# A change to a kernel

A Trainium2 kernel in raw Bass. Each change is traced through the code before it is run; then its result is given, and at the end why.

## The inputs

From the reference program:

~~~python
D_MODEL = 1024
BATCH = 1
SEQ = 256
DEPTH = 2
GRID_W = 64
CTX_LEN = 256
N_MOD = 6
NORM_EPS = 1e-6
ROPE_BASE = 10000.0
Q_BLOCK = 128
MLA_HEADS = 8
MLA_HEAD_DIM = D_MODEL // 16
MLA_ROPE_DIM = D_MODEL // 32
MLA_Q_RANK = 3 * D_MODEL // 8
MLA_KV_RANK = D_MODEL // 4
MLA_W = MLA_HEADS * MLA_HEAD_DIM
DIFF_HEADS = 4
DIFF_HEAD_DIM = D_MODEL // 16
DIFF_W = DIFF_HEADS * 2 * DIFF_HEAD_DIM
MIX_W = MLA_W + DIFF_W
IN_SIZES = (MLA_Q_RANK, MLA_KV_RANK, MLA_ROPE_DIM, DIFF_W, DIFF_W, DIFF_W)
IN_SPLITS = (384, 640, 672, 1184, 1696)
PROJ_W = 2208
PEER_HEADS = 8
PEER_TOPK = 16
N_KEYS = 128
N_EXPERTS = N_KEYS * N_KEYS
PEER_KEY_DIM = D_MODEL // 4
PEER_KEY_HALF = PEER_KEY_DIM // 2
PEER_CHUNK = 128
kernel_name = 'hybrid_mla_diffattn_peer_dit'
_drawn_inputs = setup_inputs
def setup_inputs(seed: int = 0) -> dict:
    key = jax.random.key(seed)
    ks = jax.random.split(key, 23)
    nrm = jax.random.normal
    f32 = jnp.float32
    L, D = DEPTH, D_MODEL
    def w(k, shape, fan_in):
        return nrm(k, shape, f32) * (fan_in ** -0.5)
    def gain(k, shape):
        return 1.0 + 0.02 * nrm(k, shape, f32)
    return dict(
        x=nrm(ks[0], (BATCH, SEQ, D), f32),
        c=nrm(ks[1], (BATCH, D), f32),
        ctx=nrm(ks[2], (BATCH, CTX_LEN, D), f32),
        c_ctx=nrm(ks[3], (D,), f32),
        norm_attn_g=gain(ks[4], (L, D)),
        norm_ffn_g=gain(ks[5], (L, D)),
        w_ada=0.5 * w(ks[6], (L, D, N_MOD * D), D),
        b_ada=0.01 * nrm(ks[7], (L, N_MOD * D), f32),
        w_in=w(ks[8], (L, D, PROJ_W), D),
        mla_q_norm_g=gain(ks[9], (L, MLA_Q_RANK)),
        mla_wq_up=w(ks[10], (L, MLA_Q_RANK, MLA_HEADS * MLA_HEAD_DIM), MLA_Q_RANK),
        mla_wq_rope=w(ks[11], (L, MLA_Q_RANK, MLA_HEADS * MLA_ROPE_DIM), MLA_Q_RANK),
        mla_kv_norm_g=gain(ks[12], (L, MLA_KV_RANK)),
        mla_wk_up=w(ks[13], (L, MLA_KV_RANK, MLA_W), MLA_KV_RANK),
        mla_wv_up=w(ks[14], (L, MLA_KV_RANK, MLA_W), MLA_KV_RANK),
        diff_lambda=0.1 * nrm(ks[15], (L, 4, DIFF_HEAD_DIM), f32),
        diff_subnorm_g=gain(ks[16], (L, 2 * DIFF_HEAD_DIM)),
        w_out=w(ks[17], (L, MIX_W, D), MIX_W),
        peer_wq=w(ks[18], (L, D, PEER_HEADS * PEER_KEY_DIM), D),
        peer_subkeys=w(ks[19], (L, 2, N_KEYS, PEER_KEY_HALF), PEER_KEY_HALF),
        peer_u=w(ks[20], (L, N_EXPERTS, D), D),
        peer_v=0.5 * nrm(ks[21], (L, N_EXPERTS, D), f32),
        final_norm_g=gain(ks[22], (D,)),
    )
def setup_inputs(seed=0):
    import zlib
    import numpy as np
    out = dict(_drawn_inputs(seed))
    spreads = {}
    factors = {'norm_attn_g': 6.419,
     'norm_ffn_g': 3.151,
     'b_ada': 2.713,
     'mla_q_norm_g': 8.0,
     'mla_wq_rope': 2.784,
     'mla_kv_norm_g': 8.0,
     'diff_lambda': 6.64,
     'diff_subnorm_g': 5.899,
     'final_norm_g': 2.818}
    for name, (base, spread) in spreads.items():
        noise = np.random.default_rng([zlib.crc32(name.encode()), seed]).standard_normal(out[name].shape)
        drawn = base * np.exp(spread * noise) if base else spread * noise
        out[name] = __import__('jax').numpy.asarray(drawn.astype(out[name].dtype))
    for name, factor in factors.items():
        out[name] = (out[name] * factor).astype(out[name].dtype)
    return out
~~~

## The kernel

This version passes the check below. Parts that the changes do not touch are left out, as marked.

~~~python
import math
from contextlib import ExitStack
import concourse.bass as bass
from concourse import mybir
F32 = mybir.dt.float32
U32 = mybir.dt.uint32
ALU = mybir.AluOpType
ACT = mybir.ActivationFunctionType
AX_X = mybir.AxisListType.X
P = 128
D = 1024
KD = D // P
DEPTH = 2
TILES = 4
EPS = 1e-6
QR, KVR, RD = 384, 256, 32
MH, MD = 8, 64
MQ = MD + RD
DH, DD = 4, 64
PH, TOPK, NK = 8, 16, 128
# ... lines 21 to 24 left out
WSLOTS = 5
KP = 2
HP, HW = 4, 256
GROUP = 32
STAGED = (0, 1, 2, 4, 5, 6, 7)
# ... lines 30 to 32 left out
SPAN = KD // KP
RING = 8
# ... lines 35 to 44 left out
BOTH = (0, 1)
THREE = (0, 1, 2)
CTX, LAT = 0, 1
CHUNKS = {"cq": (0, 384), "kv": (384, 288), "qd": (672, 512), "kd": (1184, 512), "vd": (1696, 512)}
PARTS = KD // KP
# ... lines 50 to 66 left out
    prior = None
# ... lines 68 to 76 left out
        prior = n
# ... lines 78 to 99 left out
    rest = [s for s in stages if s != gates]
    return rest[:after] + [gates] + rest[after:]
def outward(l, g, ts):
    out = [("out", l, g, n, ts, part) for n in range(2) for part in range(PARTS)]
    out += [("stat", l, g, t, 2) for t in ts]
    for t in ts:
# ... lines 106 to 118 stand in the diff
        cur = head and (*head, n % 2)
        out += [("pick", l, g, prev, cur), ("more", l, g, prev, cur)]
        if prev and len(prev[1]) > 1:
            out += [("also", l, g, prev, 1), ("then", l, g, prev, 1)]
        prev = cur
    return out
# ... lines 125 to 131 stand in the diff
    return s[0] in ("gates", "hnorm", "heads") or (s[0] == "rows" and s[4] == 0)
def products(l, n):
    return [("ada", l, n, q) for q in range(SPAN)]
def modulation(l, vectors):
    out = []
    for n in vectors:
        out += products(l, n) + [("adae", l, n), ("adat", l, n)]
    return out
def splits_pick(s):
    return s[0] in ("pick", "more") and s[3] is not None and len(s[3][1]) > 1
def mingle(first, second):
    out, at, done = [], 0, 0
# ... lines 144 to 149 left out
        to = done * len(second) // total
        out += second[at:to]
        at = max(at, to)
# ... lines 153 to 161 left out
    if stage[0] not in ("more", "then") or stage[3] is None:
        return []
    _, l, g, (h, ts, r), _ = stage
# ... lines 165 to 167 left out
    out, at, done = [], 0, 0
# ... lines 169 to 178 left out
        at = (s[1] * SLOTS + s[2] + AHEAD) // TOPK * TOPK
        if at >= 6 * SLOTS or s[1] < 4 <= at // SLOTS:
            at = s[1] * SLOTS + SLOTS - TOPK
        return any(at in picks_of(p) for p in seen)
# ... lines 183 to 193 left out
        to = done * len(stream) // total
# ... lines 195 to 209 left out
def spans(plan):
    out = []
    for s in plan:
        if s[0] == "slots" and out and out[-1][0] == "slots" and out[-1][1] == s[1] and out[-1][3] == s[2]:
            out[-1] = ("slots", s[1], out[-1][2], s[3])
        else:
            out.append(s)
    return out
def stream_of(b, first=0, last=SLOTS):
# ... lines 219 to 228 stand in the diff
    plan += mingle(attend[:-4], modulation(0, (3, 4, 5))) + [("mod", 0, 2)]
    plan += attend[-4:-2] + products(1, 0) + [("adae", 1, 0)] + attend[-2:] + [("adat", 1, 0)]
    plan += leave[:-2] + products(1, 1) + [("adae", 1, 1), leave[-2], ("adat", 1, 1), ("mod", 1, 1)] + first[:4] + leave[-1:]
    rest = attention(0, CTX, 1) + outward(0, CTX, (1,)) + pick_apart(0, CTX)[1] + front(0, LAT, BOTH) + attention(0, LAT, 0)
    alone, others = pick_apart(0, LAT)
    plan += weave(plan, first[4:] + rest + outward(0, LAT, (0,)) + alone[:6], stream_of(0) + stream_of(1, 0, SLOTS - AHEAD))
    joint = 2 + 4 * (PH - ALONE[0, LAT])
    rest = alone[6:] + attention(0, LAT, 1) + outward(0, LAT, (1,)) + others[:joint]
    plan += weave(plan, rest, stream_of(1, SLOTS - AHEAD) + stream_of(2, 0, SLOTS - 2 * AHEAD))
# ... lines 238 to 245 left out
    at = keys.index(("root", 1, LAT, "kv", (1,)))
# ... lines 247 to 254 left out
    at = {s: n for n, s in enumerate(plan)}
# ... lines 256 to 259 left out
PLAN = make_plan()
# ... lines 261 to 263 left out
    return stage[0] in COST and not any(at <= slot[1] * SLOTS + slot[2] + AHEAD for at in picks_of(stage))
def late(plan):
    out, before, no = [], {}, 0
# ... lines 267 to 279 left out
    at = {s: n for n, s in enumerate(out)}
# ... lines 281 to 285 left out
ADAS = [s for s in PLAN if s[0] == "ada"]
VECTORS = [s[1:3] for s in ADAS if s[3] == 0]
EARLY = sum(PLAN.index(s) < [p[0] for p in PLAN].index("slots") for s in ADAS)
def home(m):
    nth = m if m < EARLY else m - EARLY
    return STAGED[nth % len(STAGED)]
def landings(m):
    return sum(home(i) == home(m) for i in range(m + 1))
# ... lines 294 to 319 left out
class Ticks:
# ... lines 321 to 325 left out
    def so_far(self, name):
        return self.n.get(name, 0)
def backbone(nc, a, out):
    ctx = ExitStack()
    with ctx:
        def sb(name, shape, dt=F32):
            return ctx.enter_context(nc.sbuf_tensor(name, shape, dt))
        def sem(name):
            return ctx.enter_context(nc.semaphore(name))
# ... lines 335 to 342 stand in the diff
        QTM = sb("QTM", [MQ, MH, 2 * P])
        QTD = sb("QTD", [P, DH, 2 * P])
        EXPERT = sb("EXPERT", [P, RING, 2 * D])
        WT = sb("WT", [P, WSLOTS, KP, W])
        SCR = sb("SCR", [P, 4096])
        ACC = sb("ACC", [P, D])
# ... lines 349 to 401 left out
        SK = SCR[:, 2048:2048 + DEPTH * 2 * P].rearrange("p (i n) -> p i n", n=P)
# ... lines 403 to 412 left out
        TMP = SCR[:, D:D + 4 * W].rearrange("p (s n) -> p s n", s=4)
        ASM = SCR[:, D:4096].rearrange("p (s h n) -> p s h n", s=4, h=MH)
# ... lines 415 to 418 left out
        KEPT = H2[:, 1:HB, :].rearrange("p b n -> p (b n)")
        OA = KEPT[:, 0:3 * W]
        PTQ = [None, SCR[:, 2048:2560], SCR[:, 2560:3072], KEPT[:, 3 * W:4 * W]]
        YT = SCR[:, D:D + 2 * W].rearrange("p (s n) -> p s n", s=2)
        GROW = SCR[:, 2048:3072].rearrange("p (n c) -> p n c", n=2)
        WK = SCR[:, D:D + 256].rearrange("p (c n) -> p c n", c=2)
        CAND = SCR[:, D + 256:D + 512]
# ... lines 426 to 437 stand in the diff
        banks_b = [ctx.enter_context(nc.psum_tensor(f"PB{i}", [P, W], F32)) for i in range(NB)]
        VSUM = [ctx.enter_context(nc.psum_tensor(f"VS{i}", [P, W], F32)) for i in range(2)]
# ... lines 440 to 446 stand in the diff
        filled_b, emptied_b = sem("filled_b"), sem("emptied_b")
# ... lines 448 to 453 stand in the diff
        mrow_ready = sem("mrow_ready")
        mod_ready = sem("mod_ready")
        lam_sums, lam_exps = sem("lam_sums"), sem("lam_exps")
        x_ready = [sem(f"x_ready{t}") for t in range(TILES)]
        root_ready = sem("root_ready")
        rs_ready = sem("rs_ready")
        xn_ready = sem("xn_ready")
        ss_ready, sq_ready = sem("ss_ready"), sem("sq_ready")
        tmp_ready = sem("tmp_ready")
        negmax_ready, exp_ready, mixed_ready = sem("negmax_ready"), sem("exp_ready"), sem("mixed_ready")
        o_ready = sem("o_ready")
        gd_ready = sem("gd_ready")
        top_ready, topexp_ready = sem("top_ready"), sem("topexp_ready")
        idx_ready = [sem(f"idx_ready{t}") for t in range(2)]
        landed = [sem(f"landed{j}") for j in range(RING)]
        fix_set, pool_step = sem("fix_set"), sem("pool_step")
        dots_ready, gelu_ready, wei_ready, diag_ready = (sem("dots_ready"), sem("gelu_ready"), sem("wei_ready"),
                                                          sem("diag_ready"))
        used_pe, used_dve = sem("used_pe"), sem("used_dve")
        vsum_read = sem("vsum_read")
        acc_zero = sem("acc_zero")
        y_ready, stored = sem("y_ready"), sem("stored")
        dve_step, act_step = sem("dve_step"), sem("act_step")
        block = ctx.enter_context(nc.Block())
        CONSTS = [(IDN[:, :], a["ident"]), (ROW[R_C:R_C + KD, :], a["c"].rearrange("b (k p) -> (b k) p", p=P)),
# ... lines 479 to 485 left out
        TABLES = [(SK, a["peer_subkeys"].rearrange("l c k d -> k (l c) d")),
# ... lines 487 to 490 left out
                  (IOTA[:, :], a["iota"].partition_broadcast(P))]
        CONSTS_ALL, TABLES_ALL = 16 * len(CONSTS), 16 * len(TABLES)
        def pieces(stage):
            kind, l = stage[0], (stage[1] if len(stage) > 1 else 0)
            if kind == "in":
# ... lines 496 to 502 stand in the diff
                name, n, k = {"q": ("mla_wq_up", MH * MD, 3), "r": ("mla_wq_rope", MH * RD, 3),
                              "k": ("mla_wk_up", MH * MD, 2), "v": ("mla_wv_up", MH * MD, 2)}[stage[3]]
                w, c0, ks = a[name][l], 0, (0, k)
            else:
# ... lines 507 to 543 stand in the diff
                if stage[0] == "last":
                    t = stage[1]
                    for half in range(2):
                        at = slice(half * W, (half + 1) * W)
                        sp.wait_ge(y_ready, 2 * t + half + 1)
                        sp.dma_start(out[0, t * P:(t + 1) * P, at], X[:, 2 + t, at]).then_inc(stored, 16)
            sp.wait_ge(stored, 64)
        @block.gpsimd
        def _(pool):
            def unit(b, u, par, fixed):
                n = u + b * (SLOTS // UNIT)
                def wait(s, v):
                    if not fixed:
                        pool.wait_ge(s, v)
                        pool.sem_inc(pool_step, 1)
# ... lines 559 to 564 left out
                for j in range(UNIT):
# ... lines 566 to 569 left out
                    pool.indirect_dma_start(
                        out=EXPERT[:, j, :], out_offset=None, in_=a["peer_uv"],
                        in_offset=bass.IndirectOffsetOnAxis(ap=FIX[:, par, j:j + 1], axis=0),
                    ).then_inc(landed[j], 16)
            def used(m):
                if m % SPAN == SPAN - 1:
                    pool.wait_ge(ada_filled, m // SPAN + 1)
# ... lines 577 to 598 stand in the diff
                l, t = block_home(b)
                heads_before = PH * (b // 2)
                if b == 0:
                    staged(0, EARLY)
                if b == 4:
                    staged(EARLY, len(ADAS))
# ... lines 605 to 608 left out
                with pool.Fori(1 if b == 0 else 0, PH) as head:
                    pool.wait_ge(idx_ready[t % 2], head + (heads_before + 1))
                    pool.sem_inc(pool_step, 1)
                    for par in range(2):
                        unit(b, head * 2 + par, par, False)
        @block.tensor
        def _(pe):
            tick = Ticks()
# ... lines 617 to 627 stand in the diff
                    pe.sem_inc(piece_used, count)
            def fill_a():
                bank, n = ra.next()
                if n > NA:
                    pe.wait_ge(emptied_a, n - NA)
                return bank
            def fill_b():
                bank, n = rb.next()
# ... lines 636 to 638 left out
            def piece():
                n = npiece[0]
                npiece[0] += 1
                pe.wait_ge(piece_in[n % WSLOTS], 16 * (n // WSLOTS + 1))
                return WT[:, n % WSLOTS, :, :]
            def head_piece():
                n = npiece[0]
                piece()
                return WTP[:, n % WSLOTS, :, :]
# ... lines 648 to 651 left out
            def consts(_):
                pe.wait_ge(consts_in, CONSTS_ALL)
# ... lines 654 to 656 left out
            def tables(_):
                pe.wait_ge(tables_in, TABLES_ALL)
                bank = fill_b()
                turn_tiles(bank, [SK[:, i, :] for i in range(4)], P).then_inc(filled_b, 1)
            def ada(stage):
                _, l, n, q = stage
                m = ADAS.index(stage)
                no = VECTORS.index((l, n))
                if q == 0:
# ... lines 666 to 672 stand in the diff
                        rows = slice((2 * half + k) * GROUP, (2 * half + k + 1) * GROUP)
                        last = nc.tensor.matmul(VSUM[no % 2][rows, :], WIDE[:, KP * q + k, :], w[:, k, half * W:(half + 1) * W],
                                                start=(q == 0), stop=(q == SPAN - 1))
                last.then_inc(staged_used if q < SPAN - 1 else ada_filled, 1)
            def adat(stage):
                no = VECTORS.index(stage[1:3])
# ... lines 679 to 684 left out
            def norm(stage):
                for half in range(2):
                    pe.wait_ge(xn_ready, tick("norm"))
                    bank = fill_b()
                    turn_tiles(bank, [XN[:, stage[3] % 2, (4 * half + k) * P:(4 * half + k + 1) * P] for k in range(4)], P)\
                        .then_inc(filled_b, 1)
                    held["ht", stage[3], half] = rb.n
            def half_there(ts, half):
                for t in ts:
                    pe.wait_ge(emptied_b, held["ht", t, half])
# ... lines 695 to 700 left out
            def product(stage):
                kind, l, g, name, ts, part = stage
# ... lines 703 to 727 left out
            def up(stage):
                _, l, g, what, ts = stage
                pe.wait_ge(emptied_b, rb.n)
# ... lines 731 to 745 left out
            def turn(stage):
                _, l, g, what, ts = stage
                for t in ts:
                    pe.wait_ge(tmp_ready, tick("tmp"))
                    if what in ("q", "k"):
                        src = ASM[:, asm_slot(what, ts) + t, :, :]
                        for half in range(2):
                            bank = fill_b()
                            turn_tiles(bank, [src[:, 4 * half + h, :] for h in range(4)], MQ).then_inc(filled_b, 1)
                    else:
                        src = TMP[:, tmp_slot(what, ts) + t, :]
                        cols = {"qd": 4, "kd": 4, "cq": 3, "kv": 2}[what]
                        bank = fill_b()
                        turn_tiles(bank, [src[:, k * P:(k + 1) * P] for k in range(cols)], P).then_inc(filled_b, 1)
            def attn(stage):
                _, l, g, t, i = stage
                keys = 2 * P if g == CTX else 4 * P
                if i == -1:
                    pe.wait_ge(emptied_b, rb.n)
                    pe.wait_ge(emptied_a, ra.n)
                if i + 1 < UNITS:
                    u = i + 1
                    for c in range(2):
# ... lines 769 to 774 left out
                        nc.tensor.matmul(bank[:, 0:keys], q, k, start=True, stop=True).then_inc(filled_b, 1)
                if i >= 2:
                    u = i - 2
                    bank = fill_a()
                    pe.wait_ge(emptied_a, turned.pop(0))
# ... lines 780 to 798 left out
            def early(stage):
                _, l, g, t, i = stage
                keys = EARLY_TILES * P
                if i == -1:
                    pe.wait_ge(emptied_b, rb.n)
                    pe.wait_ge(emptied_a, ra.n)
                if i + 1 < UNITS:
                    u = i + 1
                    for c in range(2):
# ... lines 808 to 813 left out
                        nc.tensor.matmul(bank[:, 0:keys], q, k, start=True, stop=True).then_inc(filled_b, 1)
                if i >= 2:
                    u = i - 2
                    bank = fill_a()
                    pe.wait_ge(emptied_a, turned.pop(0))
# ... lines 819 to 833 left out
            def merge(stage):
# ... lines 835 to 837 left out
                if i == -1:
                    pe.wait_ge(emptied_b, rb.n)
                    pe.wait_ge(emptied_a, ra.n)
                j = i + 1
                if j < QUARTETS:
# ... lines 843 to 850 left out
                    last.then_inc(filled_b, 1)
                if 0 <= i < QUARTETS:
# ... lines 853 to 857 left out
                    if i >= MIXED - 1:
# ... lines 859 to 866 left out
                        last.then_inc(filled_b, 1)
                        turned.append(rb.n)
                if i >= MIXED:
                    done = i - 1
                    bank = fill_a()
                    pe.wait_ge(emptied_b, turned.pop(0))
# ... lines 873 to 879 left out
            held = {}
            def heads(stage):
                pe.wait_ge(o_ready, tick("o"))
                for half in range(2):
                    bank = fill_b()
                    turn_tiles(bank, [O[:, (4 * half + k) * P:(4 * half + k + 1) * P] for k in range(4)], P)\
                        .then_inc(filled_b, 1)
# ... lines 887 to 889 left out
            def pick_(stage):
                _, l, g, prev, cur = stage
                release()
                if prev is not None:
                    h, ts, r = prev
                    pe.wait_ge(emptied_b, held["queries", 1])
                    for t in ts:
                        bank = fill_a()
                        for c in range(2):
                            last = nc.tensor.matmul(bank[:, c * P:(c + 1) * P], QP[:, r, c, t * P:(t + 1) * P],
# ... lines 900 to 919 stand in the diff
                bank = fill_b()
                for k in range(KD):
                    if first and k % (KD // 2) == 0:
                        half_there(ts, k // (KD // 2))
                    last = nc.tensor.matmul(bank[:, mine], held["w"][k // HP][:, k % HP, c * P:(c + 1) * P], HT[:, k, mine],
                                            start=(k == 0), stop=(k == KD - 1))
                last.then_inc(filled_b, 1)
                held["queries", c] = rb.n
# ... lines 928 to 958 left out
        def _(act):
            tick = Ticks()
            rb = Ring(banks_b)
            steps = [0]
            def link(ins):
                steps[0] += 1
                ins.then_inc(act_step, 1)
                act.wait_ge(act_step, steps[0])
            def from_b():
                bank, n = rb.next()
# ... lines 969 to 974 stand in the diff
            def tables(_):
                bank = from_b()
                nc.scalar.copy(SKT[:, :, :].rearrange("p i n -> p (i n)"), bank[:, :]).then_inc(emptied_b, 1)
                act.wait_ge(lam_sums, 2 * DEPTH)
                nc.scalar.activation(LE[:, :], LS[:, :], ACT.Exp).then_inc(lam_exps, 1)
            def adae(stage):
                no = VECTORS.index(stage[1:3])
                act.wait_ge(ada_filled, no + 1)
                nc.scalar.copy(MROW[:, no % 2, :], VSUM[no % 2][:, :]).then_inc(mrow_ready, 1)
            def mean_square(tile, place, changes):
                for half in range(2):
                    at = slice(half * W, (half + 1) * W)
                    if changes:
                        act.wait_ge(x_ready[tile], 2 * changes - 1 + half)
# ... lines 989 to 991 left out
                nc.scalar.activation(NQ[:, :], NS[:, 1:2], ACT.Sqrt, scale=1.0 / D, bias=NE[:, :]).then_inc(root_ready, 1)
            def stat(stage):
# ... lines 994 to 998 left out
                if changes == 0:
                    act.wait_ge(x_in[g], 32)
                mean_square(tile, XN[:, t % 2, :], changes)
                act.wait_ge(rs_ready, tick("norm"))
                for half in range(2):
                    at = slice(half * W, (half + 1) * W)
                    nc.scalar.activation(XN[:, t % 2, at], X[:, tile, at], ACT.Copy, scale=NR[:, :]).then_inc(xn_ready, 1)
# ... lines 1006 to 1025 left out
            def turn(stage):
                _, l, g, what, ts = stage
                for t in ts:
                    keys = slice((2 * g + t) * P, (2 * g + t + 1) * P)
                    mine = slice(t * P, (t + 1) * P)
                    if what in ("q", "k"):
                        dst, at = (QTM, mine) if what == "q" else (KTM, keys)
                        for half in range(2):
                            bank = from_b()
                            nc.scalar.copy(dst[:, 4 * half:4 * half + 4, at],
                                           bank[0:MQ, :].rearrange("p (h n) -> p h n", h=4)).then_inc(emptied_b, 1)
                    elif what in ("qd", "kd"):
                        dst, at = (QTD, mine) if what == "qd" else (KTD, keys)
# ... lines 1039 to 1048 left out
            def attn(stage):
# ... lines 1050 to 1054 left out
                if u < UNITS:
# ... lines 1056 to 1062 left out
                    act.wait_ge(emptied_b, rb.n)
                    act.sem_inc(exp_ready, 1)
            def early(stage):
# ... lines 1066 to 1068 left out
                if u < UNITS:
# ... lines 1070 to 1076 left out
                    act.wait_ge(emptied_b, rb.n)
                    act.sem_inc(exp_ready, 1)
            def merge(stage):
# ... lines 1080 to 1083 left out
                if j < QUARTETS:
# ... lines 1085 to 1091 left out
                    act.wait_ge(emptied_b, rb.n)
                    act.sem_inc(exp_ready, 1)
# ... lines 1094 to 1099 left out
            def heads(stage):
                _, l, g, t = stage
                for half in range(2):
                    bank = from_b()
                    src = bank[:, :].rearrange("p (h n) -> p h n", h=4)
                    dst = HT[:, 4 * half:4 * half + 4, t * P:(t + 1) * P]
                    if half == 0:
                        nc.scalar.copy(dst, src).then_inc(emptied_b, 1)
                    else:
                        nc.scalar.activation(dst, src, ACT.Copy, scale=SUBG[:, l:l + 1]).then_inc(emptied_b, 1)
            def pick_(stage):
                key_query(stage[4], 0)
            def more(stage):
                _, l, g, prev, cur = stage
# ... lines 1114 to 1163 left out
        def _(dve):
            tick = Ticks()
            ra, rb = Ring(banks_a), Ring(banks_b)
# ... lines 1167 to 1177 left out
            def consts(_):
                nc.vector.memset(EPST[:, :], EPS)
                nc.vector.memset(ONES[:, :], 1.0)
                dve.wait_ge(consts_in, CONSTS_ALL)
# ... lines 1182 to 1188 left out
            def tables(_):
                rb.next()
                dve.wait_ge(tables_in, TABLES_ALL)
# ... lines 1192 to 1201 left out
            def wide(stage):
# ... lines 1203 to 1212 left out
                dve.sem_inc(wide_ready, 1)
            def adat(stage):
                _, l, n = stage
                bank = from_a()
                tt(MOD[:, l, KD * n:KD * (n + 1), :].rearrange("p (h k) c -> p h k c", h=2),
                   bank[:, 0:2 * KD].rearrange("p (k h c) -> p h k c", h=2, c=2),
                   COL[:, 1, l * MODS + KD * n:l * MODS + KD * (n + 1)].rearrange("p (h k) -> p h k", h=2).unsqueeze(3)
                   .to_broadcast([P, 2, KD // 2, 2]), ALU.add).then_inc(ada_added, 1)
                dve.wait_ge(ada_added, VECTORS.index((l, n)) + 1)
                free_a()
            def mod(stage):
# ... lines 1224 to 1240 left out
            def back(stage):
                _, l, g, t = stage
                b = blocks_of(l, g)[t]
                for half in range(2):
                    bank = from_a()
                    nc.vector.tensor_copy(H2[:, b % HB, half * W:(half + 1) * W], bank[:, :]).then_inc(emptied_a, 1)
# ... lines 1247 to 1261 left out
            def in_(stage):
# ... lines 1263 to 1265 left out
                if what in pend_free and pend_free[what] in turned:
                    dve.wait_ge(filled_b, turned[pend_free[what]])
                for t in ts:
# ... lines 1269 to 1271 left out
                    if what == "vd":
                        nc.vector.tensor_copy(VD[:, tile, :], bank[:, :]).then_inc(emptied_a, 1)
                    elif what in ("qd", "kd"):
                        if tile >= 2:
# ... lines 1276 to 1278 left out
                            dve.sem_inc(tmp_ready, 1)
                        else:
                            link(nc.vector.tensor_copy(tmp, bank[:, :]))
                            free_a()
                            dve.sem_inc(tmp_ready, 1)
                    else:
                        n = QR if what == "cq" else KVR
                        link(nc.vector.tensor_copy(tmp[:, 0:n], bank[:, 0:n]))
                        if what == "kv":
                            kr = KR[:, t, :].unsqueeze(1)
                            src = bank[:, n:n + RD].unsqueeze(1)
# ... lines 1290 to 1302 left out
            def free_a():
                dve.sem_inc(emptied_a, 1)
# ... lines 1305 to 1320 left out
            def up(stage):
                _, l, g, what, ts = stage
                if what in ("q", "k", "v"):
                    for t in ts:
                        bank = from_a()
                        tile = 2 * g + t
                        if what == "v":
                            nc.vector.tensor_copy(VM[:, tile, :], bank[:, :]).then_inc(emptied_a, 1)
# ... lines 1329 to 1335 left out
                else:
                    for t in ts:
                        bank = from_a()
                        asm = ASM[:, t, :, :]
                        src = bank[:, 0:MH * RD].rearrange("p (h n) -> p h n", n=RD)
# ... lines 1341 to 1345 left out
                        dve.sem_inc(tmp_ready, 1)
            def attn(stage):
# ... lines 1348 to 1350 left out
                if u < UNITS:
                    for c in range(2):
                        bank, n = rb.next()
                        dve.wait_ge(filled_b, n)
# ... lines 1355 to 1384 left out
            def early(stage):
# ... lines 1386 to 1388 left out
                if u < UNITS:
                    for c in range(2):
                        bank, n = rb.next()
                        dve.wait_ge(filled_b, n)
# ... lines 1393 to 1417 left out
            def merge(stage):
# ... lines 1419 to 1425 left out
                if j < QUARTETS:
                    bank, n = rb.next()
                    dve.wait_ge(filled_b, n)
# ... lines 1429 to 1489 left out
            def out_(stage):
# ... lines 1491 to 1493 left out
                for t in ts:
# ... lines 1495 to 1498 left out
                    tt(x, x, YT[:, n, :], ALU.add).then_inc(x_ready[2 * g + t], 1)
            def pick_(stage):
                _, l, g, prev, cur = stage
# ... lines 1502 to 1506 left out
            def more(stage):
                _, l, g, prev, cur = stage
# ... lines 1509 to 1551 left out
            def experts(l, g, h, t):
# ... lines 1553 to 1572 left out
                dve.wait_ge(idx_ready[t], PH * (b // 2) + nth + 1)
# ... lines 1574 to 1601 left out
            def close(stage):
# ... lines 1603 to 1614 left out
                for n, half in enumerate(HALVES):
# ... lines 1616 to 1619 left out
                    tt(x, x, ACC[:, half], ALU.add).then_inc(x_ready[tile], 1)
# ... lines 1621 to 1670 left out
~~~

## The check

Each version is built for the chip and then run in the instruction-level simulator with its race detector on. The run must end, and the outputs must be finite and agree with the reference within bounds. A version can fail by a data race, a semaphore race, a deadlock, NaN or inf, wrong values, a read of memory that it has not written, or a refusal by the build. The simulator fills memory that was never written with NaN and refuses most reads of bytes that still belong to an earlier tile. The race detector takes semaphore waits and drains, with what follows from them, as order. Queue order serves between TensorE's matmuls and transposes, except in the row-tile case below; on another engine it does not order a compute instruction's write after an earlier compute instruction's read, whatever the distance. It also counts as data races, when nothing orders them, two engines on one PSUM bank and 32-partition quadrant, reads included; two matmuls from different row tiles of one tiling mode into one bank and quadrant; and two Pool instructions in which different Q7 cores both read or both write the same 16 partitions, the cores being counted from each operand's start partition. A wait on an engine's compute instruction covers its earlier compute instructions. Most reads of SBUF or PSUM bytes last written under another tensor's name are refused, padding included.

## Change 1, to the kernel above

~~~diff
--- before.py
+++ after.py
@@ -106,13 +106,9 @@
         out += [("norm", l, g, t, 2), ("back", l, g, t)]
     return out
 ALONE = {(0, CTX): PH, (0, LAT): 6, (1, LAT): PH}
-STAYS = {(0, CTX): (4, 5, 6, 7)}
-FIRST = {(0, CTX): 4, (0, LAT): ALONE[0, LAT], (1, LAT): 0}
 def order_of(l, g, t):
-    n = 0 if t == 0 else FIRST[l, g]
+    n = 0 if t == 0 else ALONE[l, g]
     return [*range(n, PH), *range(n)]
-def stays(s):
-    return s[4] is not None and s[4][0] in STAYS.get((s[1], s[2]), ())
 def pick(l, g, heads):
     out, prev = [], None
     for n, head in enumerate([*heads, None]):
@@ -125,7 +121,7 @@
 def pick_apart(l, g):
     n = ALONE[l, g]
     return (pick(l, g, [(h, (0,)) for h in range(n)]),
-            pick(l, g, [(h, BOTH if h >= n else (1,)) for h in order_of(l, g, 1)]))
+            pick(l, g, [(h, BOTH) for h in range(n, PH)] + [(h, (1,)) for h in range(n)]))
 def holds(s):
     return s[0] in ("in", "out") and s[-1] < PARTS - 1
 def keeps_gates(s):
@@ -219,10 +215,12 @@
     return [("slots", b, i, i + 1) for i in range(first, last)] + ([("close", b)] if last == SLOTS else [])
 def make_plan():
     start = front(0, CTX, BOTH)
-    plan = [("consts",), ("wide", 0)] + start[:2] + [("tables",)] + modulation(0, (0,)) + products(0, 1)
-    plan += [("adae", 0, 1), start[2], ("adat", 0, 1), ("mod", 0, 1), start[3]]
+    plan = [("consts",), ("wide", 0)] + start[:2] + products(0, 0) + [("adae", 0, 0)] + products(0, 1)
+    plan += [("adat", 0, 0), ("adae", 0, 1), start[2], ("adat", 0, 1), ("mod", 0, 1), start[3]]
     for s in start[4:]:
         plan.append(s)
+        if s == ("in", 0, CTX, "qd", BOTH, PARTS - 1):
+            plan.append(("tables",))
         if s[0] == "turn":
             plan += {"kv": products(0, 2)[:3], "q": products(0, 2)[3:] + [("adae", 0, 2)], "k": [("adat", 0, 2)]}.get(s[3], [])
     attend, leave, first = gates_early(attention(0, CTX, 0), 4), outward(0, CTX, (0,)), pick_apart(0, CTX)[0]
@@ -335,8 +333,7 @@
         X = sb("X", [P, TILES, D])
         H2 = sb("H2", [P, HB, D])
         HT = sb("HT", [P, KD, 2 * P])
-        KTMW = sb("KTM", [P, MH, TILES * P])
-        KTM = KTMW[0:MQ, :, :]
+        KTM = sb("KTM", [MQ, MH, TILES * P])
         VM = sb("VM", [P, TILES, MH * MD])
         KTD = sb("KTD", [P, DH, TILES * P])
         VD = sb("VD", [P, TILES, DH * 2 * DD])
@@ -426,12 +423,6 @@
         CANW = SCR[:, D + 512:D + 768]
         HOT = SCR[:, D + 1024:D + 1536].rearrange("p (c s n) -> p c s n", c=2, s=TOPK)
         QP = SCR[:, 3072:4096].rearrange("p (r c n) -> p r c n", r=2, c=2)
-        def four(tile):
-            return tile.rearrange("p t n -> p (t n)").rearrange("p (k n) -> p k n", k=HP)
-        HOME = {(0, CTX): [KTMW[:, 0:4, 2 * P:4 * P], KTMW[:, 4:8, 2 * P:4 * P], KTD[:, :, 2 * P:4 * P], four(VM[:, 2:4, :]),
-                           four(VD[:, 2:4, :]), four(H2[:, 2:3, :]), four(X[:, 2:3, :]), four(X[:, 3:4, :])]}
-        def head_home(l, g, h, half):
-            return HOME[l, g][2 * STAYS[l, g].index(h) + half]
         def ht(k, t):
             return HT[:, k, t * P:(t + 1) * P] if t < 2 else QTD[:, k // 2, k % 2 * P:(k % 2 + 1) * P]
         banks_a = [ctx.enter_context(nc.psum_tensor(f"PA{i}", [P, W], F32)) for i in range(NA)]
@@ -440,7 +431,6 @@
         consts_in, tables_in = sem("consts_in"), sem("tables_in")
         x_in = [sem(f"x_in{g}") for g in range(2)]
         fg_in = sem("fg_in")
-        stay_in, stay_used = {at: sem(f"stay_in{at[0]}") for at in STAYS}, sem("stay_used")
         piece_in = [sem(f"piece_in{i}") for i in range(WSLOTS)]
         piece_used = sem("piece_used")
         filled_a, emptied_a = sem("filled_a"), sem("emptied_a")
@@ -448,6 +438,7 @@
         cols_set = sem("cols_set")
         silu_done = sem("silu_done")
         staged_in = [sem(f"staged_in{j}") for j in range(RING)]
+        first_in = [sem(f"first_in{m}") for m in range(len(STAGED))]
         staged_used, ada_filled = sem("staged_used"), sem("ada_filled")
         wide_ready = sem("wide_ready")
         ada_added = sem("ada_added")
@@ -496,7 +487,7 @@
                 w, (c0, n), ks = a["w_in"][l], CHUNKS[stage[3]], (KP * stage[5], KP * stage[5] + KP)
             elif kind == "out":
                 w, (c0, n), ks = a["w_out"][l], (stage[3] * W, W), (KP * stage[5], KP * stage[5] + KP)
-            elif kind == "pick" and stage[4] and not stays(stage):
+            elif kind == "pick" and stage[4]:
                 v, h = a["peer_wq"][l].rearrange("(k p) n -> p k n", p=P), stage[4][0]
                 return [(v[:, k:k + HP, h * HW:(h + 1) * HW], HP, HW) for k in range(0, KD, HP)]
             elif kind == "up":
@@ -507,37 +498,31 @@
                 return []
             v = w.rearrange("(k p) n -> p k n", p=P)
             return [(v[:, k:min(k + KP, ks[1]), c0:c0 + n], min(k + KP, ks[1]) - k, n) for k in range(ks[0], ks[1], KP)]
+        def staging(m):
+            _, l, n, q = ADAS[m]
+            v = a["w_ada"][l].rearrange("(k p) n -> p k n", p=P)
+            return (EXPERT[:, home(m), :].rearrange("p (k n) -> p k n", k=KP),
+                    v[:, q * KP:(q + 1) * KP, n * D:(n + 1) * D])
         KEYS_ISSUED = sum(len(pieces(s)) for s in PLAN[:PLAN.index(("up", 1, LAT, "v", (1,))) + 1]) - WSLOTS + 1
-        X_LAT_AFTER = ("pick", 0, CTX, (2, (1,), 0), (3, (1,), 1))
-        STAY_LAST = ("more", 0, CTX, (6, (1,), 0), (7, (1,), 1))
         @block.sync
         def _(sp):
             for dst, src in CONSTS:
                 sp.dma_start(dst, src).then_inc(consts_in, 16)
-            for dst, src in TABLES:
-                sp.dma_start(dst, src).then_inc(tables_in, 16)
-            def stay(l, g, n):
-                v, h = a["peer_wq"][l].rearrange("(k p) n -> p k n", p=P), STAYS[l, g][n // 2]
-                k = n % 2 * HP
-                sp.dma_start(HOME[l, g][n], v[:, k:k + HP, h * HW:(h + 1) * HW]).then_inc(stay_in[l, g], 16)
-            xt = [a["ctx"][0, 0:P, :], a["ctx"][0, P:2 * P, :], a["x"][0, 0:P, :], a["x"][0, P:2 * P, :]]
-            for t in range(2):
-                sp.dma_start(X[:, t, :], xt[t]).then_inc(x_in[CTX], 16)
-            sp.wait_ge(staged_in[STAGED[5]], 16)
+            sp.wait_ge(first_in[5], 16)
             n = 0
             for stage in PLAN:
                 for src, k, cols in pieces(stage):
+                    if n == WSLOTS:
+                        for dst, entry in TABLES:
+                            sp.dma_start(dst, entry).then_inc(tables_in, 16)
                     if n >= WSLOTS:
                         sp.wait_ge(piece_used, n - WSLOTS + 1)
                     to = WTP[:, n % WSLOTS, :, :] if k == HP else WT[:, n % WSLOTS, 0:k, 0:cols]
                     sp.dma_start(to, src).then_inc(piece_in[n % WSLOTS], 16)
                     n += 1
-                if stage[:3] == ("in", 0, CTX) and stage[3] in ("kd", "vd"):
-                    stay(0, CTX, PARTS * ("kd", "vd").index(stage[3]) + stage[5])
-                if stage == X_LAT_AFTER:
-                    sp.wait_ge(stay_used, 1)
+                if stage == ("out", 0, CTX, 0, (0,), 0):
                     for t in range(2, TILES):
-                        sp.dma_start(X[:, t, :], xt[t]).then_inc(x_in[LAT], 16)
+                        sp.dma_start(X[:, t, :], a["x"][0, (t - 2) * P:(t - 1) * P, :]).then_inc(x_in[LAT], 16)
                 if stage == ("close", 4):
                     sp.wait_ge(xn_ready, FINAL_GAIN_AFTER)
                     sp.dma_start(X[:, 0, :], a["final_norm_g"].partition_broadcast(P)).then_inc(fg_in, 16)
@@ -577,22 +562,19 @@
                 else:
                     pool.wait_ge(staged_used, m // SPAN * (SPAN - 1) + m % SPAN + 1)
             def staged(m0, m1):
-                if m0 == 0:
-                    pool.wait_ge(consts_in, CONSTS_ALL)
-                for m in range(m0, m1):
-                    _, l, n, q = ADAS[m]
+                for m in range(m0 if m0 else len(STAGED), m1):
                     j = home(m)
                     if m == EARLY + LATE_PIECE:
                         pool.wait_ge(piece_used, KEYS_ISSUED)
+                    if m == 2 * SPAN:
+                        pool.wait_ge(piece_in[WSLOTS - 1], 16)
                     if m >= m0 + len(STAGED):
                         used(m - len(STAGED))
                     elif m0 > 0 and j % 4 < BY_PE:
                         pool.wait_ge(used_pe, (4 * QUADS - 2 + j // 4) * BY_PE + j % 4 + 1)
                     elif m0 > 0:
                         pool.wait_ge(used_dve, 4 * QUADS - 2 + j // 4 + 1)
-                    v = a["w_ada"][l].rearrange("(k p) n -> p k n", p=P)
-                    pool.dma_start(EXPERT[:, j, :].rearrange("p (k n) -> p k n", k=KP),
-                                   v[:, q * KP:(q + 1) * KP, n * D:(n + 1) * D]).then_inc(staged_in[j], 16)
+                    pool.dma_start(*staging(m)).then_inc(staged_in[j], 16)
                 pool.wait_ge(ada_filled, m1 // SPAN)
                 pool.wait_ge(ada_added, m1 // SPAN)
             for b in range(6):
@@ -617,11 +599,7 @@
             ra, rb = Ring(banks_a), Ring(banks_b)
             npiece = [0]
             owed = []
-            held = {}
             def release():
-                if "stay" in held:
-                    pe.wait_ge(filled_b, held.pop("stay"))
-                    pe.sem_inc(stay_used, 1)
                 while owed:
                     s, n, count = owed.pop()
                     pe.wait_ge(s, n)
@@ -666,7 +644,10 @@
                     pe.wait_ge(wide_ready, 1 if m < EARLY else 2)
                     if m >= EARLY:
                         pe.wait_ge(vsum_read, min(7 + no - EARLY // SPAN, 8))
-                pe.wait_ge(staged_in[home(m)], 16 * landings(m))
+                if m < len(STAGED):
+                    pe.wait_ge(first_in[m], 16)
+                else:
+                    pe.wait_ge(staged_in[home(m)], 16 * (landings(m) - 1))
                 w = EXPERT[:, home(m), :].rearrange("p (k n) -> p k n", k=KP)
                 for k in range(KP):
                     for half in range(2):
@@ -900,20 +881,13 @@
                                                     SKT[:, 2 * l + c, :], start=True, stop=True)
                         last.then_inc(filled_a, 1)
                 if cur is not None:
-                    if stays(stage):
-                        pe.wait_ge(stay_in[l, g], 32 * len(STAYS[l, g]))
-                        held["w"] = [head_home(l, g, cur[0], half) for half in range(2)]
-                    else:
-                        held["w"] = [head_piece() for k in range(0, KD, HP)]
+                    held["w"] = [head_piece() for k in range(0, KD, HP)]
                     key_query(cur, 0, prev is None)
             def more(stage):
                 cur = stage[4]
                 if cur is not None:
                     key_query(cur, 1)
-                    if not stays(stage):
-                        owed.append((filled_b, rb.n, KD // HP))
-                    elif stage == STAY_LAST:
-                        held["stay"] = rb.n
+                    owed.append((filled_b, rb.n, KD // HP))
             def key_query(cur, c, first=False):
                 h, ts, r = cur
                 mine = slice(ts[0] * P, (ts[-1] + 1) * P)
@@ -969,6 +943,10 @@
                 act.wait_ge(filled_b, n)
                 return bank
             def consts(_):
+                for m in range(len(STAGED)):
+                    nc.scalar.dma_start(*staging(m)).then_inc(first_in[m], 16)
+                    if m < 2:
+                        nc.scalar.dma_start(X[:, m, :], a["ctx"][0, m * P:(m + 1) * P, :]).then_inc(x_in[CTX], 16)
                 act.wait_ge(cols_set, 1)
                 nc.scalar.activation(ST[:, :, :].rearrange("p c k -> p (c k)"), COL[:, 0, 0:2 * KD], ACT.Silu)\
                     .then_inc(silu_done, 1)
~~~

### Trace

1. Hunks in order.
   - `STAYS`, `FIRST` and `stays` go; `order_of` starts at `ALONE`; `pick_apart` spells its order out.
   - `make_plan` moves `("adat",0,0)` behind `products(0,1)` and `("tables",)` behind the last `qd` part.
   - `KTM` becomes a 96-partition tensor; `HOME` and `four` go.
   - `stay_in` and `stay_used` go; seven `first_in` come.
   - `pieces` covers every pick; `staging(m)` is factored out.
   - Sync issues TABLES at `n == WSLOTS` and the latent X after an `out` stage.
   - Pool starts staging at m = 7, drops its `consts_in` wait, and waits `piece_in[4]` at m = 8.
   - PE waits `first_in` or `staged_in` and drops its stay code.
   - ACT issues seven stagings and two X loads.

2. Head order. Do `order_of` and `pick_apart` still agree? For (0, CTX), ALONE is 8, so `range(8, 8)` is empty and t=1 takes heads 0..7; `pick_apart` gives `(h, (1,))` for 0..7. For (0, LAT), n=6: 6, 7 as BOTH, then 0..5, and `order_of` gives 6, 7, 0..5. For (1, LAT), 0..7 before and after. The lists match. (1, CTX) was a key of neither ALONE nor FIRST.

3. Pieces per head. A pick with `cur` yields KD/HP = 2 pieces. PE calls `head_piece()` twice, and `more` owes `(filled_b, rb.n, KD // HP)`, which is 2. The following `pick_` calls `release()`, including the closing one with `cur` None. Head 0 takes two slots of five, head 1 two more; head 0's pair is released before head 1's is taken. Sync and PE count pieces in the same stage order, and `KEYS_ISSUED` is recomputed from the same `pieces`. Counts balance.

4. The first `held = {}` is deleted. Is the name still bound? `held = {}` before `def heads` remains in the same enclosing function, and the stage functions are closures called through the plan. `norm` therefore finds it. The one reader of `"stay"` went with `release`'s branch.

5. First stagings. With `home(m) = STAGED[m]` for m = 0..6, ACT fills slots 0, 1, 2, 4, 5, 6, 7, each with its own semaphore. PE waits `first_in[m] >= 16` for m < 7. At m = 7, home is 0, `landings` is 2, and the wait is `16 * (2 - 1)` = 16, which is Pool's first increment there. A later landing k waits 16·(k−1), and late ones count through the same `landings`. Each home had exactly one landing among m < 7, so the subtraction is exact.

6. Can Pool overwrite slot 0 while PE still reads it? At m = 7, `m >= 0 + 7`, so `used(0)` waits `staged_used >= 1`, incremented by PE's last matmul of m = 0, itself behind `first_in[0]`. At m = 10, `used(3)` waits `ada_filled >= 1`. The second call starts at EARLY and keeps its `used_pe` and `used_dve` waits. The ACT-queue write, PE read and Pool write are ordered by semaphores, which matters because the Trainium skill says no queue orders two DMAs' data.

7. Does the wait at m = 8 close a cycle? Pool needs `piece_in[4] >= 16`. Sync issues pieces 0..4 without `piece_used`, after `first_in[5]`. ACT issues that DMA at the head of `consts`, before `cols_set`. The chain ends there. Piece 9 reuses slot 4 only after `piece_used >= 5`, hence after PE's own wait on slot 4, so the two landings cannot jointly make up the first 16.

8. Removed waits. Pool's `consts_in` guarded no operand of the stagings: source is DRAM, destination EXPERT. The `stay_used` wait guarded X tiles 2 and 3 as weight homes; those homes are gone. Their load now follows `("out", 0, CTX, 0, (0,), 0)`, the first item `outward` produces, and ACT still waits `x_in[g]` at 32. X tiles 0 and 1 add 16 each to `x_in[CTX]`, also 32.

9. Moved `adat`. PE writes VS1 for vector 1 while ACT copies VS0: separate tensors and banks. Vector 2 returns to VS0 after `turn kv`, behind adat(0,0) and adat(0,1) in PE order. ACT's write of MROW[0] for vector 2 waits `ada_filled >= 3`, after PE's adat(0,0). DVE's `ada_added` values still go 1, 2. The lines of PE `adat` are left out, so its `mrow_ready` wait is not visible.

10. Moved `tables`: is `tables_in` reachable? Sync issues TABLES before the sixth piece, ahead of the `piece_used` wait in that trip, so PE, waiting there, does not starve Sync. The B ring is advanced on PE, ACT and DVE alike at that stage. The inner loop names `entry`, leaving `src` for the piece.

11. SK's memory. SK is SCR[2048:2560], which is also TMP slot 2 and part of ASM slot 1. Is any of that written between the old place and the new? ACT's stat writes to XN already preceded tables, with the SK DMA in flight, so XN should not overlap. The `in` stages up to `qd` write TMP at `tmp_slot(what, ts) + t`; `tmp_slot` and `front`'s chunk order are left out. If `qd` runs first with slots 0 and 1, columns 1024..2047, SK is untouched. If `kv` ran earlier in slots 2 and 3, DMA and DVE would race. Issuing TABLES after five pieces fits a four-piece `qd` chunk at the front, but that is inference.

12. After tables, a DVE write into slot 2 waits for a later PE product's fill, and that completion covers PE's read of SK. Early use of a rope table is unlikely: `if tile >= 2` separates latent tiles in `qd` and `kd`, and the context branch is a plain copy. Lambda consumers and `mod`'s body are left out.

13. `KTM` as [96, 8, 512] keeps its visible indexing, `dst[:, 4 * half:4 * half + 4, at]`, and frees no bytes another access needs. Semaphores grow by five, and the list is below the 256 on the core, of which some are reserved.

14. Weighing. All printed protocols close. The riskiest new access is the table DMA into SCR[2048:2560] beside early TMP writes; the deciding slot map is unseen, so a data race remains the main alternative. The riskiest visible one, reuse of EXPERT slots, is closed by `used(m - len(STAGED))`. A pass is forecast.

Verdict before the run: it passes the check (chance of passing: 68 in 100).

### Result

The version passed the check. It also gave the right result on a Trainium2 chip.

## Why change 1 passed

A near version failed with a data race:

~~~text
RaceCondition: Single-core race (core 0)
WRITE(WT) without proper synchronization with prior op WRITE(WT) that updates piece_in1 to 576, but this WRITE only waited on piece_in1 >= 560. Both are SDMA packets (numbered per (queue, engine) ring, over the whole run, in the order their producers registered them): prior is packets on HWDGE queue of SP (qSPDynamicHW) engines 0,1,2,3,4,5,6,7,8,9,10,11,12,13,14,15 (#194 on engine 0); current is packets on HWDGE queue of SP (qSPDynamicHW) engines 0,1,2,3,4,5,6,7,8,9,10,11,12,13,14,15 (#198 on engine 0): same ring (engine 0), but no packet from #194 up to (not including) #198 carries DMB or WB, [cut]
[cut]
~~~

From that version to this one (the hunks that bear on the fault; 15 others are left out):

~~~diff
--- before.py
+++ after.py
@@ -512,17 +509,11 @@
             for dst, src in CONSTS:
                 sp.dma_start(dst, src).then_inc(consts_in, 16)
-            for dst, src in TABLES:
-                sp.dma_start(dst, src).then_inc(tables_in, 16)
-            def stay(l, g, n):
-                v, h = a["peer_wq"][l].rearrange("(k p) n -> p k n", p=P), STAYS[l, g][n // 2]
-                k = n % 2 * HP
-                sp.dma_start(HOME[l, g][n], v[:, k:k + HP, h * HW:(h + 1) * HW]).then_inc(stay_in[l, g], 16)
-            xt = [a["ctx"][0, 0:P, :], a["ctx"][0, P:2 * P, :], a["x"][0, 0:P, :], a["x"][0, P:2 * P, :]]
-            for t in range(2):
-                sp.dma_start(X[:, t, :], xt[t]).then_inc(x_in[CTX], 16)
-            sp.wait_ge(staged_in[STAGED[5]], 16)
+            sp.wait_ge(first_in[5], 16)
             n = 0
             for stage in PLAN:
                 for src, k, cols in pieces(stage):
+                    if n == WSLOTS:
+                        for dst, entry in TABLES:
+                            sp.dma_start(dst, entry).then_inc(tables_in, 16)
                     if n >= WSLOTS:
                         sp.wait_ge(piece_used, n - WSLOTS + 1)
@@ -532,9 +523,5 @@
                 if stage == ("out", 0, CTX, 0, (0,), 0):
                     for t in range(2, TILES):
-                        sp.dma_start(X[:, t, :], xt[t]).then_inc(x_in[LAT], 16)
-                if stage == ("in", 1, LAT, "vd", (1,), PARTS - 1):
-                    sp.wait_ge(x_ready[3], 4)
-                    for n in range(2):
-                        stay(1, LAT, n)
+                        sp.dma_start(X[:, t, :], a["x"][0, (t - 2) * P:(t - 1) * P, :]).then_inc(x_in[LAT], 16)
                 if stage == ("close", 4):
                     sp.wait_ge(xn_ready, FINAL_GAIN_AFTER)
~~~

The riskiest spot is Sync's piece loop. One Python variable `n` chooses both the WT slot and the `piece_used` wait, and this version runs three other loops inside the stage loop. They leave `n` alone: tables use `for dst, entry in TABLES`, which also spares `src`, the latent X load uses `for t in range(2, TILES)`, and the `last` stage uses `for half in range(2)`. So `if n >= WSLOTS` and `sp.wait_ge(piece_used, n - WSLOTS + 1)` hold throughout.

The near version broke this with `for n in range(2):` around `stay(1, LAT, n)`. After it, `n` is 1: the next piece goes to slot 1 and skips the wait, since 1 < 5. The message fits. `piece_in1` at 576 is slot 1's 36th landing, true piece 1 + 5·35 = 176, while the later write had only 560 behind it. Likely #194 is that piece, followed by piece 177, two stay loads, and #198 as the misnumbered piece that writes over slot 1; the message does not name these stages.

The deciding rule is the code's slot-reuse wait. The Trainium skill's DMA page supplies why it is needed: descriptors on one engine and queue start in order, but an earlier one may not have finished writing. The kernel before change 1 had no loop over `n` there; its stays were issued singly.

The trace in hindsight. The forecast was right. Steps 3 and 10 decided it: Sync and PE count pieces alike, and "The inner loop names `entry`, leaving `src`". That tests the right scope hazard, but for `src`; the counter `n`, which the near version lost, was not checked by name, and `for t` in the X load was not tested.



Steps 9, 11 and 12 rest on left-out lines: PE's `adat`, `tmp_slot`, the chunk order in `front`, the lambda consumers and `mod`'s body. The pass settles, for the simulator, the doubt about SK's load beside early TMP writes; it does not show which slots `qd` uses. The chip run gave the right result, which alone proves no ordering.

To carry over. When a change adds a loop inside a DMA-issuing function that keeps a running slot counter, check that no new loop variable reuses the counter's or the source's name, since a reset counter picks a wrong slot and can skip the reuse wait.
